# A change to a kernel

A Trainium2 kernel in raw Bass. Each change is traced through the code before it is run; then its result is given, and at the end why.

## The inputs

From the reference program:

~~~python
D_MODEL = 1024
BATCH = 1
SEQ = 1024
DEPTH = 2
GRID_W = 64
CTX_LEN = 256
N_HEADS = 8
QK_NOPE_DIM = 64
QK_ROPE_DIM = 32
QK_HEAD_DIM = QK_NOPE_DIM + QK_ROPE_DIM
V_HEAD_DIM = 64
Q_LORA_RANK = 256
KV_LORA_RANK = 128
MLA_WIDTH = N_HEADS * V_HEAD_DIM
ROPE_AXIS_DIM = QK_ROPE_DIM // 2
ROPE_BASE = 10000.0
Q_BLOCK = 128
FOURIER_GROUPS = 4
FOURIER_GROUP_DIM = 128
FOURIER_WIDTH = FOURIER_GROUPS * FOURIER_GROUP_DIM
MIX_WIDTH = MLA_WIDTH + FOURIER_WIDTH
IN_PROJ_WIDTH = Q_LORA_RANK + KV_LORA_RANK + QK_ROPE_DIM + FOURIER_WIDTH
N_EXPERTS = 16
N_EXPERT_GROUPS = 4
EXPERTS_PER_GROUP = N_EXPERTS // N_EXPERT_GROUPS
TOP_K = 2
D_EXPERT = 256
EXPERT_BLOCK = 128
EPS = 1e-6
kernel_name = "hymba_mla_fnet_grouped_moe_dit"
_drawn_inputs = setup_inputs
def setup_inputs(seed: int = 0) -> dict:
    key = jax.random.key(seed)
    ks = jax.random.split(key, 24)
    D, L, E = D_MODEL, DEPTH, N_EXPERTS
    nrm = lambda k, shape, fan_in: jax.random.normal(k, shape, jnp.float32) * fan_in ** -0.5
    gain = lambda k, shape: 1.0 + 0.02 * jax.random.normal(k, shape, jnp.float32)
    return {
        "x": jax.random.normal(ks[0], (BATCH, SEQ, D), jnp.float32),
        "c": jax.random.normal(ks[1], (BATCH, D), jnp.float32),
        "ctx": jax.random.normal(ks[2], (BATCH, CTX_LEN, D), jnp.float32),
        "c_ctx": jax.random.normal(ks[3], (D,), jnp.float32),
        "w_ada": nrm(ks[4], (L, D, 6 * D), D) * 0.5,
        "b_ada": 0.01 * jax.random.normal(ks[5], (L, 6 * D), jnp.float32),
        "norm_mix": gain(ks[6], (L, D)),
        "norm_ffn": gain(ks[7], (L, D)),
        "w_in": nrm(ks[8], (L, D, IN_PROJ_WIDTH), D),
        "q_a_norm": gain(ks[9], (L, Q_LORA_RANK)),
        "w_q_b": nrm(ks[10], (L, Q_LORA_RANK, N_HEADS * QK_HEAD_DIM), Q_LORA_RANK),
        "kv_a_norm": gain(ks[11], (L, KV_LORA_RANK)),
        "w_kv_b": nrm(ks[12], (L, KV_LORA_RANK, N_HEADS * (QK_NOPE_DIM + V_HEAD_DIM)), KV_LORA_RANK),
        "q_norm": gain(ks[13], (L, QK_HEAD_DIM)),
        "k_norm": gain(ks[14], (L, QK_HEAD_DIM)),
        "w_fourier": nrm(ks[15], (L, FOURIER_GROUPS, FOURIER_GROUP_DIM, FOURIER_GROUP_DIM), FOURIER_GROUP_DIM),
        "w_out": nrm(ks[16], (L, MIX_WIDTH, D), MIX_WIDTH),
        "router_w": nrm(ks[17], (D, E), D),
        "router_bias": 0.01 * jax.random.normal(ks[18], (E,), jnp.float32),
        "w_gate": nrm(ks[19], (L, E, D, D_EXPERT), D),
        "w_up": nrm(ks[20], (L, E, D, D_EXPERT), D),
        "w_down": nrm(ks[21], (L, E, D_EXPERT, D), D_EXPERT),
    }
def setup_inputs(seed=0):
    import zlib
    import numpy as np
    out = dict(_drawn_inputs(seed))
    spreads = {}
    factors = {'ctx': 3.375,
     'norm_mix': 3.587,
     'q_a_norm': 8.0,
     'kv_a_norm': 4.187,
     'q_norm': 8.0,
     'k_norm': 8.0}
    for name, (base, spread) in spreads.items():
        noise = np.random.default_rng([zlib.crc32(name.encode()), seed]).standard_normal(out[name].shape)
        drawn = base * np.exp(spread * noise) if base else spread * noise
        out[name] = __import__('jax').numpy.asarray(drawn.astype(out[name].dtype))
    for name, factor in factors.items():
        out[name] = (out[name] * factor).astype(out[name].dtype)
    return out
~~~

## The kernel

This version passes the check below. Parts that the changes do not touch are left out, as marked.

~~~python
from contextlib import ExitStack
import numpy as np
import concourse.bass as bass
from concourse import mybir
P = 128
D = 1024
KD = D // P
SEQ, CTX = 1024, 256
LAT_TILES, CTX_TILES = SEQ // P, CTX // P
TILES = CTX_TILES + LAT_TILES
TOK = TILES * P
DEPTH = 2
# ... lines 13 to 16 left out
FG, FD = 4, 128
# ... lines 18 to 37 left out
def constant_tile():
# ... lines 39 to 42 left out
    put("ident", np.eye(P))
# ... lines 44 to 75 left out
def build_backbone(nc, x, c, ctx, c_ctx, w_ada, b_ada, norm_mix, norm_ffn, w_in, q_a_norm, w_q_b,
                   kv_a_norm, w_kv_b, q_norm, k_norm, w_fourier, w_out, router_w, router_bias,
                   w_gate, w_up, w_down, cst, tid, out):
    es = ExitStack()
    with es:
        def sb(name, shape, dt=F32):
            return es.enter_context(nc.sbuf_tensor(name, shape, dt))
        def sem(name):
            return es.enter_context(nc.semaphore(name))
        def dram(name, shape, dt=F32):
            return nc.dram_tensor(name, shape, dt, kind="Internal").ap()
        rows_d = dram("rows_d", (DEPTH, 2, 6 * D))
        qT_d = dram("qT_d", (TILES, QK, HEADS * P))
        xmid_d = dram("xmid_d", (TOK, D))
        xnext_d = dram("xnext_d", (TOK, D))
        f_d = dram("f_d", (TOK, D))
        NBMAX = 2 * TOK // P + NE
        ids_d = dram("ids_d", (NBMAX * P, 1), I32)
        yb_d = dram("yb_d", (NBMAX * P, D))
# ... lines 95 to 98 left out
        ident = k("ident")
        KV = sb("KV", [P, 15360])
        ZO = sb("ZO", [P, TILES * FW])
        R1 = sb("R1", [P, 13312])
        R2 = sb("R2", [P, 11776])
        TID = sb("TID", [P, TILES], I32)
        PR = sb("PR", [67, DEPTH, P])
        PCOL = sb("PCOL", [P, DEPTH, 67])
        CR = sb("CR", [KD, 2, P])
        CE = sb("CE", [KD, 2, P])
        SC = sb("SC", [P, KD, 2])
        MOD = sb("MOD", [P, DEPTH, 2, 48])
        ROWS = sb("ROWS", [96, P])
        GN = sb("GN", [P, DEPTH, 2, QK])
        WF = sb("WF", [P, FG * FD])
        FM = sb("FM", [P, 2, FG * FD])
        RW = sb("RW", [P, KD, NE])
# ... lines 116 to 119 left out
        FB = sb("FB", [1, NE], I32)
        BE = sb("BE", [1, NBMAX], I32)
        DST = sb("DST", [P, 2, TILES], I32)
        WT = sb("WT", [P, 2, TILES])
        IDS = sb("IDS", [P, NBMAX], I32)
        IDX = sb("IDX", [P, 4], I32)
        PS = es.enter_context(nc.psum_tensor("PS", [P, 8, 512], F32))
        def bank(b, lo=0, hi=512):
# ... lines 128 to 134 stand in the diff
        wqb = R1[:, 7424:8960].rearrange("p (k n) -> p k n", k=2)
        wkv = R1[:, 8960:9984]
        UV = R1[:, 0:8192].rearrange("p (z g n) -> p z g n", z=2, g=FG)
        FT = R1[:, 8192:13312].rearrange("p (g n) -> p g n", g=FG)
        wout = R1[:, 0:8192].rearrange("p (k n) -> p k n", k=KD)
        def take(sizes):
            o, views = 0, []
            for s in sizes:
                views.append(R2[:, o:o + s])
                o += s
            assert o <= 11776, o
# ... lines 146 to 152 stand in the diff
        dst_ = sem("dve_step")
        ast_ = sem("act_step")
        pst_ = sem("pool_step")
        pool_turns = sem("pool_turns")
        x_in, wb_in = sem("x_in"), sem("wb_in")
        xstd, xrstd, xn_ready, xT_ps, hT_ready = sem("xstd"), sem("xrstd"), sem("xn_ready"), sem("xT_ps"), sem("hT_ready")
        z_ps, c_ps, z_ready, c_ready, cstd = sem("z_ps"), sem("c_ps"), sem("z_ready"), sem("c_ready"), sem("cstd")
        crstd, cn_ready, cTn_ps, cT_ready, qkv_ps = sem("crstd"), sem("cn_ready"), sem("cTn_ps"), sem("cT_ready"), sem("qkv_ps")
        qv_ready, k_ready, kr_ready = sem("qv_ready"), sem("k_ready"), sem("kr_ready")
        wsq, wss, wstd, wg_ready, wr_ready = sem("wsq"), sem("wss"), sem("wstd"), sem("wg_ready"), sem("wr_ready")
        qkT_ps, q_staged, kT_ready, q_stored = sem("qkT_ps"), sem("q_staged"), sem("kT_ready"), sem("q_stored")
        wf_in, fm_ps, fm_ready, y_ready = sem("wf_in"), sem("fm_ps"), sem("fm_ready"), sem("y_ready")
        uv_ps, uv_act, uv_dve, ft_ps, ft_ready = sem("uv_ps"), sem("uv_act"), sem("uv_dve"), sem("ft_ps"), sem("ft_ready")
        qs_in = [sem(f"qs_in{h}") for h in range(HEADS)]
        s_ps, nmax, p_ready, rinv, o_ps, o_ready = (sem("s_ps"), sem("nmax"), sem("p_ready"), sem("rinv"),
                                                    sem("o_ps"), sem("o_ready"))
        pT_ps = [sem(f"pT_ps{i}") for i in range(3)]
        pT_ready = [sem(f"pT_ready{i}") for i in range(3)]
        CS = CTX_TILES * HEADS
        wo_in, rd_in, xd_in = sem("wo_in"), sem("rd_in"), [sem("xd_in0"), sem("xd_in1")]
        o_staged, oT_ps, oT_ready, fx_ready, op_ps = sem("o_staged"), sem("oT_ps"), sem("oT_ready"), sem("fx_ready"), sem("op_ps")
        gx_ready, x1_ready, fstd, f0_ready, f_ready = sem("gx_ready"), sem("x1_ready"), sem("fstd"), sem("f0_ready"), sem("f_ready")
        xm_out, f_out, fT_ps, fTa, fTd, rt_ps = [sem("xm_out0"), sem("xm_out1")], [sem("f_out0"), sem("f_out1")], sem("fT_ps"), sem("fTa"), sem("fTd"), sem("rt_ps")
        rw_in, lexp, M_ready, rk_ps, dest_ready = sem("rw_in"), sem("lexp"), sem("M_ready"), sem("rk_ps"), sem("dest_ready")
        id0_ready, id0_out, ids_out, ids_in, idf_ready, ids_ps, ids_ready = (sem("id0_ready"), sem("id0_out"), sem("ids_out"), sem("ids_in"),
                                                                  sem("idf_ready"), sem("ids_ps"), sem("ids_ready"))
        we_in = [sem("we_in0"), sem("we_in1")]
        idx_ready, xg_in = sem("idx_ready"), [sem("xg_in0"), sem("xg_in1")]
        bT_ps, bTa, bTd, gu_ps, gexp, act_ready, aT_ps, aT_ready, yb_ps, yba, ybd = (
            sem("bT_ps"), sem("bTa"), sem("bTd"), sem("gu_ps"), sem("gexp"), sem("act_ready"), sem("aT_ps"),
            sem("aT_ready"), sem("yb_ps"), sem("yba"), sem("ybd"))
        yb_out = [sem("yb_out0"), sem("yb_out1")]
        g2_in, y_in, xm_in, xo_ready, xo_out = sem("g2_in"), [sem("y_in0"), sem("y_in1")], [sem("xm_in0"), sem("xm_in1")], sem("xo_ready"), [sem("xo_out0"), sem("xo_out1")]
        cmb = sem("cmb")
        block = es.enter_context(nc.Block())
        def ge(eng, s, v):
            if not isinstance(v, int) or v > 0:
                eng.wait_ge(s, v)
# ... lines 191 to 193 left out
            def add(self, ins):
                ins.then_inc(self.s, 1)
                self.n += 1
# ... lines 197 to 201 left out
        def loop(eng, chain, lo, hi, body):
            if chain is None:
                with eng.Fori(lo // 2, hi // 2) as j:
                    body(2 * j, j, 0)
                    body(2 * j + 1, j, 1)
                return
            b0, n0 = chain.base, chain.n
            per = count(chain, body)
            with eng.Fori(lo // 2, hi // 2) as j:
                chain.base = b0 + n0 + (j - lo // 2) * per
                chain.n = 0
                body(2 * j, j, 0)
                body(2 * j + 1, j, 1)
                assert chain.n == per, (chain.n, per)
            chain.base, chain.n = b0, n0 + (hi // 2 - lo // 2) * per
        def count(chain, body):
            return 2 * body.steps
        def mixer_steps(eng, chain, step):
# ... lines 220 to 222 left out
            loop(eng, chain, 2, TILES - 2, step)
# ... lines 224 to 227 left out
        def context_steps(l, attend, ahead):
# ... lines 229 to 233 left out
            ahead(*after[0])
            ahead(*after[1])
# ... lines 236 to 238 left out
        def lat_steps(attend, n, tile, last):
            for h in range(HEADS):
                nxt = None if last and h >= HEADS - 2 else (n + (h >= HEADS - 2), (h + 2) % HEADS, TILES)
                attend(n, h, TILES, tile, nxt)
        (xbuf, xn, hT_, c0, c1, cn, cT_, Wr, Wq, Wg, rt, qst_) = take(
            [D, D, D, CW, CW, 384, 384, 2 * HEADS * QK, 2 * HEADS * QK, 2 * HEADS * QK, 512, HEADS * P])
        csb = [c0, c1]
        hT = hT_.rearrange("p (k n) -> p k n", k=KD)
# ... lines 247 to 255 left out
        xd0, xd1, Ost, mx0, mx1, tg, ff0, ff1, fTb = take([D, D, 512, D, D, D, D, D, D])
        xd, mx = [xd0, xd1], [a.rearrange("p (k n) -> p k n", k=KD) for a in (mx0, mx1)]
        fr = [ff0, ff1]
        fT = fTb.rearrange("p (k n) -> p k n", k=KD)
        xg0, xg1, bt0, bt1, Es, Rs, a0, a1, at0, yo0, yo1 = take([D, D, D, D, DE, DE, DE, DE, DE, D, D])
        xg, bT = [xg0, xg1], [a.rearrange("p (k n) -> p k n", k=KD) for a in (bt0, bt1)]
# ... lines 262 to 264 left out
        G2, ya0, ya1, yb0, yb1, xm0, xm1 = take([2 * D, D, D, D, D, D, D])
# ... lines 266 to 269 left out
        G6v, GSv, GW, NBL, NBI_, PE1, PE2, CB, CB2, IDF, USE, ORD, ORD2 = [R2[:, 2048 + o:2048 + o + n] for o, n in
            ((0, 240), (240, 40), (280, 40), (320, 16), (336, 16), (352, 16), (368, 16), (384, 576), (960, 40), (1000, 128), (1400, 16), (1416, 16), (1432, 16))]
        NBI = NBI_.bitcast(I32)
        IDR = R2[:, 3200:3200 + P].bitcast(I32)
        IDG = R2[:, 3328:3328 + 40]
        def mirrored(n):
            return 3 * (min(n, 20) // 5) + max(0, min(n, 20) % 5 - 2)
        def first_tile(l):
            return 0 if l == 0 else CTX_TILES
        def nblocks(l):
            return 2 * (TILES - first_tile(l)) + NE
        @block.sync
        def _(sp):
            sp.sem_inc(we_in[1], 16)
            sp.sem_inc(q_stored, 16)
            sp.dma_start(CST[:], cst[:, :]).then_inc(cst_in, 16)
            sp.dma_start(CR[:, 0, :], c.rearrange("a (k n) -> (a k) n", k=KD)).then_inc(cin, 16)
            sp.dma_start(CR[:, 1, :], c_ctx.rearrange("(k n) -> k n", k=KD)).then_inc(cin, 16)
            for l in range(DEPTH):
                sp.dma_start(PR[0:48, l, :], b_ada[l].rearrange("(k n) -> k n", n=P)).then_inc(prm_in, 16)
                sp.dma_start(PR[48:56, l, :], norm_mix[l].rearrange("(k n) -> k n", n=P)).then_inc(prm_in, 16)
                sp.dma_start(PR[56:64, l, :], norm_ffn[l].rearrange("(k n) -> k n", n=P)).then_inc(prm_in, 16)
# ... lines 292 to 308 stand in the diff
            sp.dma_start(RW[:], router_w.rearrange("(k p) e -> p k e", p=P)).then_inc(rw_in, 16)
# ... lines 310 to 332 stand in the diff
                def step(t, h, u, cur=True, nxt=True, qkv=True, qt=True, l=l, B=B):
                    if nxt:
                        ge(sp, xn_ready, B + t + 1)
                        if l > 0:
                            src = xnext_d[bass.ds((t + 1) * P, P), :]
                        elif isinstance(t, int) and t + 1 < CTX_TILES:
                            src = ctx[0, (t + 1) * P:(t + 2) * P, :]
                        else:
                            src = x[0, bass.ds((t + 1 - CTX_TILES) * P, P), :]
                        sp.dma_start(xbuf, src).then_inc(x_in, 16)
                    if qt:
                        sp.wait_ge(q_staged, B + t - 1)
                        sp.dma_start(qT_d[bass.ds(t - 2, 1)].rearrange("a d n -> (a d) n"), qst_[0:QK, :]).then_inc(q_stored, 16)
# ... lines 346 to 348 left out
                def qload(n, tile, h):
                    if not isinstance(n, int) or n > QB:
                        sp.wait_ge(s_ps, HEADS * (n - 1) + h + 1)
                    sp.dma_start(QS[0:QK, h, :], qT_d[bass.ds(tile, 1), :, h * P:(h + 1) * P].rearrange("a d n -> (a d) n")
# ... lines 353 to 357 left out
                    for t in range(CTX_TILES):
                        for h in range(HEADS):
                            qload(n0 + t, t, h)
                    n0 += CTX_TILES
                for h in range(HEADS):
                    qload(n0, CTX_TILES, h)
                sp.wait_ge(ft_ps, (12 if l == 0 else 20))
                sp.dma_start(wout, w_out[l].rearrange("(k p) n -> p k n", p=P)).then_inc(wo_in, 16)
# ... lines 366 to 371 stand in the diff
                for s in range(2):
                    sp.dma_start(rowsD[:, s].rearrange("p v n -> p (v n)"),
                                 rows_d[l, s:s + 1, 2 * D:5 * D].to_broadcast([P, 3 * D])).then_inc(rd_in, 16)
                def load_expert(o, u, l=l):
                    e = sp.value_load(EO[0:1, bass.ds(o, 1)], min_val=0, max_val=NE - 1)
                    w = wslot[u]
                    gu = w[:, 0:KD * 2 * DE].rearrange("p (k z n) -> p k z n", k=KD, z=2)
                    for z, src in ((0, w_gate), (1, w_up)):
                        sp.dma_start(gu[:, :, z, :], src[l, bass.ds(e, 1)].rearrange("a (k p) n -> p (a k) n", p=P)
                                     ).then_inc(we_in[u], 16)
                    sp.dma_start(w[:, KD * 2 * DE:].rearrange("p (k n) -> p k n", n=D),
                                 w_down[l, bass.ds(e, 1)].rearrange("a (k p) n -> p (a k) n", p=P)).then_inc(we_in[u], 16)
                DB = 0 if l == 0 else TILES
                def dstep(t, h, u, l=l, DB=DB, t0=t0):
# ... lines 386 to 388 left out
                    if l > 0:
                        src = xnext_d[bass.ds(t * P, P), :]
                    elif isinstance(t, int) and t < CTX_TILES:
                        src = ctx[0, t * P:(t + 1) * P, :]
                    else:
                        src = x[0, bass.ds((t - CTX_TILES) * P, P), :]
                    sp.dma_start(xd[u], src).then_inc(xd_in[u], 16)
                def dstore(t, h, u, DB=DB, t0=t0):
                    d = t + (DB - t0)
                    sp.wait_ge(x1_ready, d + 1)
                    sp.dma_start(xmid_d[bass.ds(t * P, P), :], xd[u]).then_inc(xm_out[u], 16)
                    sp.wait_ge(f_ready, d + 1)
                    sp.dma_start(f_d[bass.ds(t * P, P), :], fr[u]).then_inc(f_out[u], 16)
# ... lines 402 to 409 left out
                loop(sp, None, CTX_TILES, TILES - 2, dboth)
# ... lines 411 to 415 left out
                NB = nblocks(l)
                sp.wait_ge(ids_out, 16 * 2 * dn)
                sp.dma_start(IDR[0:NB, :], ids_d[0:NB * P].rearrange("(b p) a -> b (p a)", p=P)).then_inc(ids_in, 16)
                BB = 0 if l == 0 else nblocks(0)
                load_expert(0, 0)
                load_expert(1, 1)
                def experts(e, h, u, BB=BB):
                    fb = sp.value_load(FB[0:1, bass.ds(e - 1, 1)], min_val=0, max_val=NBMAX)
# ... lines 424 to 429 stand in the diff
                for s in range(2):
                    sp.dma_start(G2[:, s], rows_d[l, s:s + 1, 5 * D:6 * D].to_broadcast([P, D])).then_inc(g2_in, 16)
                def cload(t, h, u, DB=DB, t0=t0):
                    hh = h + (DB - t0) // 2
                    ge(sp, xo_out[u], 16 * hh)
                    sp.dma_start(xm[u], xmid_d[bass.ds(t * P, P), :]).then_inc(xm_in[u], 16)
                def cstore(t, h, u, DB=DB, t0=t0, l=l):
                    sp.wait_ge(xo_ready, t + (DB - t0) + 1)
                    dst = xnext_d[bass.ds(t * P, P), :] if l == 0 else out[0, bass.ds((t - CTX_TILES) * P, P), :]
# ... lines 439 to 444 left out
                loop(sp, None, t0, TILES - 2, cboth)
# ... lines 446 to 452 left out
        def _(pe):
            pe.wait_ge(cst_in, 16)
            pe.wait_ge(prm_in, 16 * 5 * DEPTH)
            pe.wait_ge(csilu, 1)
            for s in range(2):
                mm = pe.transpose(bank(7, 8 * s, 8 * s + 8), CR[:, s, :], ident[0:KD, 0:KD])
            mm.then_inc(cT_ps, 1)
            for l in range(DEPTH):
                mm = pe.transpose(bank(6, P * l, P * l + 67), PR[:, l, :], ident[0:67, 0:67])
# ... lines 462 to 491 stand in the diff
                        ge(pe, z_ready, B + t)
                        for kk in range(KD):
                            mm = pe.matmul(bank(3), hT[:, kk, :], win[:, kk, CW:INW], start=(kk == 0), stop=(kk == KD - 1))
                        mm.then_inc(z_ps, 1)
                        ge(pe, cstd, B + t)
                        for kk in range(KD):
                            mm = pe.matmul(bank(2, 0, CW), hT[:, kk, :], win[:, kk, 0:CW], start=(kk == 0), stop=(kk == KD - 1))
                        mm.then_inc(c_ps, 1)
                    if qt:
                        pe.wait_ge(wr_ready, B + t - 1)
                        for hh in range(2 * HEADS):
                            mm = pe.transpose(PS[0:QK, 4 + hh // 4, (hh % 4) * P:(hh % 4 + 1) * P], W3[2][:, hh, :], ident)
                        mm.then_inc(qkT_ps, 1)
                    if nxt:
                        pe.wait_ge(xn_ready, B + t + 2)
                        for kk in range(KD):
                            mm = pe.transpose(bank(kk // 4, (kk % 4) * P, (kk % 4 + 1) * P), xn[:, kk * P:(kk + 1) * P], ident)
                        mm.then_inc(xT_ps, 1)
                    if qkv:
# ... lines 511 to 514 left out
                        for kk in range(2):
                            pe.matmul(bank(4, 0, 480), cT[:, kk, :], wqb[:, kk, 0:480], start=(kk == 0), stop=(kk == 1))
                        for kk in range(2):
                            pe.matmul(bank(5, 0, 288), cT[:, kk, :], wqb[:, kk, 480:768], start=(kk == 0), stop=(kk == 1))
                        pe.matmul(bank(6), cT[:, 2, :], wkv[:, 0:512], start=True, stop=True)
                        pe.matmul(bank(7), cT[:, 2, :], wkv[:, 512:1024], start=True, stop=True).then_inc(qkv_ps, 1)
                    if cur:
# ... lines 522 to 524 left out
                        for kk in range(3):
                            mm = pe.transpose(bank(5, kk * P, (kk + 1) * P), cn[:, kk * P:(kk + 1) * P], ident)
# ... lines 527 to 534 left out
                for g in range(FG):
# ... lines 536 to 548 left out
                for g in range(FG):
# ... lines 550 to 557 left out
                if l == 0:
                    pe.wait_ge(y_ready, 2)
                    for g in range(FG):
# ... lines 561 to 568 left out
                    for g in range(FG):
# ... lines 570 to 626 left out
                def project(t, u, DB=DB, t0=t0):
# ... lines 628 to 631 left out
                    for half in range(2):
                        for kk in range(KD):
                            mm = pe.matmul(bank(2 * u + half), mx[u][:, kk, :], wout[:, kk, half * 512:(half + 1) * 512],
                                           start=(kk == 0), stop=(kk == KD - 1))
                    mm.then_inc(op_ps, 1)
                def route(t, u, DB=DB, t0=t0):
# ... lines 638 to 641 left out
                    for kk in range(KD):
                        mm = pe.transpose(bank(5 + kk // 4, (kk % 4) * P, (kk % 4 + 1) * P), fr[u][:, kk * P:(kk + 1) * P], ident)
# ... lines 644 to 646 left out
                    for kk in range(KD):
                        mm = pe.matmul(PS[:, 7, bass.ds(t * NE, NE)], fT[:, kk, :], RW[:, kk, :], start=(kk == 0), stop=(kk == KD - 1))
                    mm.then_inc(rt_ps, 1)
                def dstep(t, h, u, first=False, last=False):
                    project(t, u)
                    if not last:
# ... lines 653 to 658 left out
                loop(pe, None, t0 + 2, TILES - 2, dstep)
                dstep(TILES - 2, 0, 0)
                dstep(TILES - 1, 0, 1, last=True)
# ... lines 662 to 666 left out
                NB = nblocks(l)
                pe.wait_ge(idf_ready, l + 1)
                pe.transpose(bank(2, 0, NB), IDF[0:NB, :], ident[0:NB, 0:NB]).then_inc(ids_ps, 1)
                pe.wait_ge(ids_ready, l + 1)
                BB = 0 if l == 0 else nblocks(0)
                def btrans(b, h, u, BB=BB):
# ... lines 673 to 675 left out
                    for kk in range(KD):
                        mm = pe.transpose(bank(kk // 4, (kk % 4) * P, (kk % 4 + 1) * P), xg[u][:, kk * P:(kk + 1) * P], ident)
                    mm.then_inc(bT_ps, 1)
                def gate_up(b, e, u, BB=BB, l=l):
# ... lines 680 to 685 left out
                    for kk in range(KD):
                        mm = pe.matmul(bank(2 + u), bT[u][:, kk, :], KV[:, bass.ds(off + kk * 512, 512)],
                                       start=(kk == 0), stop=(kk == KD - 1))
                    mm.then_inc(gu_ps, 1)
                def down(b, e, u, BB=BB):
                    pe.wait_ge(act_ready, BB + b + 1)
                    ge(pe, aT_ready, BB + b)
                    for kk in range(2):
                        mm = pe.transpose(bank(4, kk * P, (kk + 1) * P), aa[u][:, kk * P:(kk + 1) * P], ident)
# ... lines 695 to 698 left out
                    off = (e % 2) * WSLOT + KD * 2 * DE
                    for half in range(2):
                        for kk in range(2):
                            mm = pe.matmul(bank(5 + half), aT[:, kk, :], KV[:, bass.ds(off + kk * D + half * 512, 512)],
                                           start=(kk == 0), stop=(kk == 1))
                    mm.then_inc(yb_ps, 1)
                def expert_of(b):
                    return pe.value_load(BE[0:1, bass.ds(b, 1)], min_val=0, max_val=NE - 1)
# ... lines 707 to 715 left out
                    btrans(2 * j + 3, j + 1, 1)
                    down(2 * j + 1, e1, 1)
                pair(0)
                with pe.Fori(1, NB // 2 - 1) as j:
                    pair(j)
                e0, e1 = expert_of(NB - 2), expert_of(NB - 1)
                gate_up(NB - 1, e1, 1)
                down(NB - 2, e0, 0)
# ... lines 724 to 729 stand in the diff
            for l in range(DEPTH):
# ... lines 731 to 736 stand in the diff
                        ge(act, wss, B + t - 1)
                        ge(act, xrstd, B + t + 1)
                        act.activation(Wq[:, 0:D], xbuf, ACT.Square, scale=1.0 / 32, accum_out=sm[:, 0:1]).then_inc(ast_, 1)
                        nch = ch.n
                        ch.n += 1
                        ch.wait()
                        act.activation(sm[:, 1:2], sm[:, 0:1], ACT.Sqrt, bias=EPSC[:, 0:1]).then_inc(xstd, 1)
                    if cur:
                        act.wait_ge(z_ps, B + t + 1)
                        act.activation(ZO[:, bass.ds(t * FW, FW)], bank(3), ACT.Copy).then_inc(z_ready, 1)
# ... lines 747 to 749 left out
                        act.activation(csb[u], bank(2, 0, CW), ACT.Copy).then_inc(c_ready, 1)
# ... lines 751 to 756 left out
                    if qt:
                        act.wait_ge(qkT_ps, B + t - 1)
                        ge(act, q_stored, 16 * (B + t - 2) + 16)
                        act.activation(qst[0:QK, 0:4, :].rearrange("p h n -> p (h n)"), PS[0:QK, 4, :], ACT.Copy)
                        act.activation(qst[0:QK, 4:8, :].rearrange("p h n -> p (h n)"), PS[0:QK, 5, :], ACT.Copy).then_inc(q_staged, 1)
                    if qkv:
                        act.wait_ge(qkv_ps, B + t)
                        ge(act, wg_ready, B + t - 1)
                        act.activation(Wr[:, 0:480], bank(4, 0, 480), ACT.Copy).then_inc(ast_, 1)
                        act.activation(Wr[:, 480:768], bank(5, 0, 288), ACT.Copy).then_inc(ast_, 1)
                        act.wait_ge(k_ready, B + t)
                        for i in range(2):
                            ins = act.activation(V[:, bass.ds((t - 1) * 512 + i * 256, 256)].rearrange("p (h d) -> p h d", h=4),
                                                 bank(6 + i).rearrange("p (h d) -> p h d", h=4)[:, :, NOPE:], ACT.Copy)
# ... lines 771 to 781 left out
                for g in range(FG):
                    for r in (0, 4, 2, 1, 3):
                        act.wait_ge(uv_ps, 28 * l + n + 1)
                        act.activation(UV[:, :, g, r:SEQ:8], bank(n % 4, 0, 256).rearrange("p (z m) -> p z m", z=2),
                                       ACT.Copy).then_inc(uv_act, 1)
                        n += 1
                for m in range(8):
# ... lines 789 to 793 left out
                    act.activation(FT[:, g, CTX + chk * 512:CTX + (chk + 1) * 512], bank(4 + m % 4), ACT.Copy).then_inc(ft_ready, 1)
                if l == 0:
                    for g in range(FG):
                        for i in range(2):
                            act.wait_ge(uv_ps, n + 1)
                            act.wait_ge(ft_ps, 8)
                            act.activation(UV[:, :, g, i:CTX:2], bank(n % 4, 0, 256).rearrange("p (z m) -> p z m", z=2),
                                           ACT.Copy, scale=2.0).then_inc(uv_act, 1)
                            n += 1
                def soft(n, h, nk):
# ... lines 804 to 806 left out
                    act.activation(pr[h % 2][:, 0:nk * P], PS[:, b:b + 3, :].rearrange("p b n -> p (b n)")[:, 0:nk * P], ACT.Exp,
                                   bias=sm[:, 50 + h % 2:51 + h % 2], scale=SCALE, accum_out=sm[:, 52 + h % 2:53 + h % 2]
                                   ).then_inc(p_ready, 1)
                def attend(n, h, nk, tile, nxt):
                    s = HEADS * n + h
                    if nk > 4:
                        act.wait_ge(pT_ps[1], s + 1 - CS)
                        act.activation(pT[h % 2][:, 4:8, :].rearrange("p j n -> p (j n)"), bank(7), ACT.Copy).then_inc(pT_ready[1], 1)
                    act.wait_ge(rinv, s + 1)
                    act.wait_ge(o_ps, s + 1)
                    act.activation(ZO[:, bass.ds(tile * 512 + h * VDIM, VDIM)], bank(7, 0, VDIM), ACT.Copy,
# ... lines 818 to 821 left out
                with act.Fori(0, LAT_TILES - 1) as j:
# ... lines 823 to 825 left out
                def oev(t, u, DB=DB, t0=t0):
# ... lines 827 to 829 left out
                    act.activation(mx[u][:, 0:4, :].rearrange("p k n -> p (k n)"), bank(4), ACT.Copy).then_inc(oT_ready, 1)
# ... lines 831 to 838 left out
                def fTev(t, u, DB=DB, t0=t0):
# ... lines 840 to 842 left out
                    act.activation(fT[:, 0:4, :].rearrange("p k n -> p (k n)"), bank(5), ACT.Copy).then_inc(fTa, 1)
# ... lines 844 to 873 left out
                def bev(b, u, BB=BB):
                    act.wait_ge(bT_ps, BB + b + 1)
                    ge(act, gu_ps, BB + b - 1)
                    act.activation(bT[u][:, 0:4, :].rearrange("p k n -> p (k n)"), bank(0), ACT.Copy).then_inc(bTa, 1)
# ... lines 878 to 881 left out
                def yev(b, h, u, BB=BB):
                    act.wait_ge(yb_ps, BB + b + 1)
                    ge(act, yb_out[u], 16 * (h + BB // 2))
                    act.activation(yo[u][:, 0:512], bank(5), ACT.Copy).then_inc(yba, 1)
                    act.wait_ge(yba, BB + b + 1)
                    act.wait_ge(ybd, BB + b + 1)
                    act.dma_start(yb_d[bass.ds(b * P, P), :], yo[u]).then_inc(yb_out[u], 16)
# ... lines 889 to 905 left out
        def _(pool):
# ... lines 907 to 911 left out
            for l in range(DEPTH):
                B = TILES * l
                t0 = first_tile(l)
                if l == 0:
                    pool.wait_ge(gn_in, 16 * 2 * DEPTH)
                def step(t, h, u, cur=True, nxt=True, qkv=True, qt=True, B=B, l=l):
                    if nxt:
# ... lines 919 to 922 left out
                        pool.tensor_scalar(xn, xbuf, sm[:, 2:3], None, ALU.mult).then_inc(xn_ready, 1)
                    if cur:
# ... lines 925 to 929 left out
                        pool.tensor_scalar(cn[:, QR:384], csb[u][:, QR:384], sm[:, 9:10], None, ALU.mult).then_inc(cn_ready, 1)
                    if qkv:
# ... lines 932 to 935 left out
                        pool.tensor_copy(W4[0][:, 1, :, NOPE:QK],
                                         csb[1 - u][:, 384:CW].unsqueeze(1).to_broadcast([P, HEADS, ROPE])).then_inc(kr_ready, 1)
# ... lines 938 to 950 left out
                def stage(t, u, DB=DB, t0=t0):
# ... lines 952 to 954 left out
                    pool.tensor_copy(Ost, ZO[:, bass.ds(t * 512, 512)]).then_inc(o_staged, 1)
                    ge(pool, op_ps, d - 1)
                    carry()
                    pool.tensor_copy(mx[u][:, 4:8, :], FT[:, :, bass.ds(t * P, P)]).then_inc(fx_ready, 1)
# ... lines 959 to 967 left out
                def dpool(t, h, u, last=False):
                    if not last:
# ... lines 970 to 974 left out
                loop(pool, None, t0 + 2, TILES - 2, dpool)
                dpool(TILES - 2, TILES // 2 - 1, 0)
                dpool(TILES - 1, TILES // 2 - 1, 1, last=True)
# ... lines 978 to 984 left out
                for kk in range(2):
                    for t in range(t0, TILES):
                        pool.indirect_dma_start(ids_d, bass.IndirectOffsetOnAxis(ap=DST[:, kk, t:t + 1], axis=0),
                                                TID[:, t:t + 1], None).then_inc(ids_out, 16)
                NB = nblocks(l)
                BB = 0 if l == 0 else nblocks(0)
                pool.wait_ge(ids_ready, l + 1)
                def gather(b, h, u, BB=BB):
# ... lines 993 to 996 left out
                    pool.tensor_copy(IDX[:, u:u + 1], IDS[:, bass.ds(b, 1)]).then_inc(idx_ready, 1)
                    pool.wait_ge(idx_ready, BB + b + 1)
                    carry()
                    pool.indirect_dma_start(xg[u], None, f_d, bass.IndirectOffsetOnAxis(ap=IDX[:, u:u + 1], axis=0)).then_inc(xg_in[u], 16)
                gather(0, 0, 0)
                gather(1, 0, 1)
                loop(pool, None, 2, NB, gather)
                pool.wait_ge(yb_ps, BB + NB)
                for u in range(2):
                    pool.wait_ge(yb_out[u], 16 * (BB + NB) // 2)
                def cg(t, h, u, DB=DB, t0=t0):
# ... lines 1008 to 1012 left out
                    for kk in range(2):
                        pool.tensor_copy(IDX[:, 2 * kk + u:2 * kk + u + 1], DST[:, kk, bass.ds(t, 1)]).then_inc(pst_, 1)
# ... lines 1015 to 1017 left out
                    for kk, dst in enumerate((ya[u], yb[u])):
                        pool.indirect_dma_start(dst, None, yb_d, bass.IndirectOffsetOnAxis(ap=IDX[:, 2 * kk + u:2 * kk + u + 1], axis=0)
# ... lines 1020 to 1024 left out
                loop(pool, pc, CTX_TILES, TILES, cg)
# ... lines 1026 to 1028 left out
        def _(dve):
            ch = Chain(dve, dst_)
            ch(dve.memset(EPSC[:], EPS))
            dve.wait_ge(cexp, 1)
            ch(dve.tensor_scalar(CE[:], CE[:], 1.0, None, ALU.add))
            ch(dve.reciprocal(CE[:], CE[:]))
            dve.tensor_tensor(CR[:], CR[:], CE[:], ALU.mult).then_inc(csilu, 1)
            dve.wait_ge(cT_ps, 1)
            dve.tensor_copy(SC[:].rearrange("p k s -> p s k"), bank(7, 0, 16).rearrange("p (s k) -> p s k", s=2)).then_inc(sc_ready, 1)
# ... lines 1038 to 1060 stand in the diff
                def step(t, h, u, cur=True, nxt=True, qkv=True, qt=True, B=B, l=l):
                    if nxt:
                        dve.wait_ge(xstd, B + t + 2)
                        ge(dve, xn_ready, B + t + 1)
                        dve.reciprocal(sm[:, 2:3], sm[:, 1:2]).then_inc(xrstd, 1)
                    if cur:
                        dve.wait_ge(cstd, B + t + 1)
                        ge(dve, cn_ready, B + t)
                        dve.reciprocal(sm[:, 8:10], sm[:, 6:8]).then_inc(crstd, 1)
                    if qt:
                        dve.wait_ge(qkT_ps, B + t - 1)
                        for i in range(2):
                            ins = dve.tensor_copy(kT[0:QK, 4 * i:4 * i + 4, bass.ds((t - 2) * P, P)],
                                                  PS[0:QK, 6 + i, :].rearrange("p (h n) -> p h n", h=4))
                        ins.then_inc(kT_ready, 1)
                    if nxt:
# ... lines 1077 to 1079 left out
                        for kk in range(KD):
                            ins = dve.tensor_scalar(hT[:, kk, :], bank(kk // 4, (kk % 4) * P, (kk % 4 + 1) * P),
                                                    MOD[:, l, s, 8 + kk:9 + kk], MOD[:, l, s, kk:kk + 1], ALU.mult, ALU.add)
# ... lines 1083 to 1091 left out
                    if cur:
                        dve.wait_ge(cTn_ps, B + t + 1)
                        ge(dve, qkv_ps, B + t)
                        for kk in range(3):
                            ins = dve.tensor_scalar(cT[:, kk, :], bank(5, kk * P, (kk + 1) * P), PCOL[:, l, 64 + kk:65 + kk], None, ALU.mult)
                        ins.then_inc(cT_ready, 1)
                    if qkv:
# ... lines 1099 to 1103 left out
                        ch(dve.tensor_tensor(W3[2], W3[2], sm[:, 32:48].unsqueeze(2).to_broadcast([P, 2 * HEADS, QK]), ALU.mult))
                        rot = W3[2][:, :, NOPE:QK]
                        rcos = CST[:, bass.ds(_AT["rc"][0] + (t - 1) * ROPE, ROPE)]
                        rsin = CST[:, bass.ds(_AT["rs"][0] + (t - 1) * ROPE, ROPE)]
# ... lines 1108 to 1110 left out
                        for q in range(2):
                            for a in range(2):
                                ch.add(dve.tensor_tensor(t4[:, :, a, q, :], r4[:, :, a, 1 - q, :],
                                                         s4[:, a, q, :].unsqueeze(1).to_broadcast([P, 2 * HEADS, 8]), ALU.mult))
                        ch.wait()
                        ch(dve.tensor_tensor(rot, rot, rcos.unsqueeze(1).to_broadcast([P, 2 * HEADS, ROPE]), ALU.mult))
# ... lines 1117 to 1134 left out
                for o, src, sg, add in ((4, 1024, rh, 0), (5, 1536, rh, 1024), (6, 1024, -rh, 0)):
                    ch.add(dve.scalar_tensor_tensor(Yf[:, o * 512:(o + 1) * 512], z[:, src:src + 512], sg, Fd[:, add:add + 512], ALU.mult, ALU.add))
                ch(dve.scalar_tensor_tensor(Yf[:, 7 * 512:], z[:, 1536:2048], rh, Fd[:, 1024:1536], ALU.mult, ALU.subtract))
                dve.sem_inc(y_ready, 1)
                n = 0
                for g in range(FG):
                    for r in (0, 4, 2, 1, 3):
                        dve.wait_ge(uv_ps, 28 * l + n + 1)
                        dve.wait_ge(uv_act, 28 * l + n + 1)
                        if r not in (0, 4):
                            src = bank(n % 4, 0, 256).rearrange("p (z m) -> p z m", z=2)
                            for zz in range(2):
                                ins = dve.tensor_scalar(UV[:, zz, g, 8 - r:SEQ:8][:, ::-1], src[:, zz, :], (1.0, -1.0)[zz], None, ALU.mult)
# ... lines 1148 to 1164 left out
                def vmax(n, h, nk):
# ... lines 1166 to 1169 left out
                    dve.tensor_scalar(sm[:, 50 + h % 2:51 + h % 2], sm[:, 48 + h % 2:49 + h % 2], -SCALE, None, ALU.mult).then_inc(nmax, 1)
# ... lines 1171 to 1192 left out
                def gated(t, u, DB=DB, t0=t0):
                    d = t + (DB - t0)
                    s = 1 if isinstance(t, int) and t < CTX_TILES else 0
                    dve.wait_ge(op_ps, d + 1)
                    ge(dve, fstd, d)
                    ge(dve, x1_ready, d)
                    dve.tensor_tensor(tg.rearrange("p (a n) -> p a n", a=2), PS[:, 2 * u:2 * u + 2, :],
                                      rowsD[:, s, 0, :].rearrange("p (a n) -> p a n", a=2), ALU.mult).then_inc(gx_ready, 1)
# ... lines 1201 to 1206 left out
                def dvd(t, h, u, last=False, first=False, DB=DB, t0=t0):
# ... lines 1208 to 1212 left out
                    dve.scalar_tensor_tensor(fr[u], xd[u], sm[:, 2:3], rowsD[:, s, 2, :], ALU.mult, ALU.mult).then_inc(f0_ready, 1)
# ... lines 1214 to 1326 left out
                def silu(b, u, BB=BB):
# ... lines 1328 to 1333 left out
                    dve.tensor_tensor(aa[u], Rs, up, ALU.mult).then_inc(act_ready, 1)
# ... lines 1335 to 1338 left out
                def yevd(b, h, u, BB=BB):
                    dve.wait_ge(yb_ps, BB + b + 1)
                    ge(dve, yb_out[u], 16 * (h + BB // 2))
                    dve.tensor_copy(yo[u][:, 512:D], bank(6)).then_inc(ybd, 1)
# ... lines 1343 to 1366 left out
                def comb(t, h, u, DB=DB, t0=t0):
# ... lines 1368 to 1374 left out
                    dve.tensor_tensor(xm[u], xm[u], ya[u], ALU.add).then_inc(xo_ready, 1)
                    dve.wait_ge(xo_ready, t + (DB - t0) + 1)
# ... lines 1377 to 1400 left out
~~~

## The check

Each version is built for the chip and then run in the instruction-level simulator with its race detector on. The run must end, and the outputs must be finite and agree with the reference within bounds. A version can fail by a data race, a semaphore race, a deadlock, NaN or inf, wrong values, a read of memory that it has not written, or a refusal by the build. The simulator fills memory that was never written with NaN and refuses most reads of bytes that still belong to an earlier tile.

## Change 1, to the kernel above

~~~diff
--- before.py
+++ after.py
@@ -128,7 +128,9 @@
             return PS[:, b, lo:hi]
         kT = KV[:, 0:HEADS * TOK].rearrange("p (h n) -> p h n", h=HEADS)
         V = KV[:, 10240:15360]
-        wada = [KV[:, 4096 * u:4096 * (u + 1)].rearrange("p (k n) -> p k n", k=KD) for u in range(2)]
+        ADP = 6 * D // 512
+        wada = [KV[:, 4096 * u:4096 * (u + 1)].rearrange("p (k n) -> p k n", k=KD) for u in range(3)]
+        arow = [R2[0:2, 10240 + 512 * u:10752 + 512 * u] for u in range(3)]
         wslot = [KV[:, WSLOT * u:WSLOT * (u + 1)] for u in range(2)]
         rowsD = KV[:, 9216:15360].rearrange("p (s v n) -> p s v n", s=2, v=3)
         win = R1[:, 0:KD * INW].rearrange("p (k n) -> p k n", k=KD)
@@ -146,7 +148,8 @@
             return views
         cst_in, cin, prm_in, gn_in = sem("cst_in"), sem("cin"), sem("prm_in"), sem("gn_in")
         cexp, csilu, cT_ps, sc_ready = sem("cexp"), sem("csilu"), sem("cT_ps"), sem("sc_ready")
-        ada_in = [sem("ada_in0"), sem("ada_in1")]
+        ada_in = [sem(f"ada_in{u}") for u in range(3)]
+        arow_ready, arow_out, raw_in, raw_ps = sem("arow_ready"), [sem(f"arow_out{u}") for u in range(3)], sem("raw_in"), sem("raw_ps")
         ada_mm, mod_done, rows_ps, rows_ready, rows_out = (sem("ada_mm"), sem("mod_done"), sem("rows_ps"),
                                                            sem("rows_ready"), sem("rows_out"))
         prm_ps, prm_ready = sem("prm_ps"), sem("prm_ready")
@@ -292,17 +295,6 @@
                 sp.dma_start(PR[64:66, l, :], q_a_norm[l].rearrange("(k n) -> k n", n=P)).then_inc(prm_in, 16)
                 sp.dma_start(PR[66:67, l, :], kv_a_norm[l].rearrange("(k n) -> k n", n=P)).then_inc(prm_in, 16)
             for l in range(DEPTH):
-                def ada(t, h, u, l=l):
-                    ge(sp, ada_mm, 12 * l + t - 1)
-                    sp.dma_start(wada[u], w_ada[l].rearrange("(k p) n -> p k n", p=P)[:, :, bass.ds(t * 512, 512)]
-                                 ).then_inc(ada_in[u], 16)
-                if l == 0:
-                    ada(0, 0, 0)
-                    ada(1, 0, 1)
-                    loop(sp, None, 2, 12, ada)
-                else:
-                    loop(sp, None, 0, 12, ada)
-            for l in range(DEPTH):
                 sp.dma_start(GN[:, l, 0, :], q_norm[l:l + 1, :].to_broadcast([P, QK])).then_inc(gn_in, 16)
                 sp.dma_start(GN[:, l, 1, :], k_norm[l:l + 1, :].to_broadcast([P, QK])).then_inc(gn_in, 16)
             sp.dma_start(TID[:], tid[:, :]).then_inc(rw_in, 16)
@@ -310,23 +302,23 @@
             sp.dma_start(RB[:], router_bias.rearrange("(a e) -> a e", a=1).to_broadcast([P, NE])).then_inc(rw_in, 16)
             sp.wait_ge(id0_ready, 1)
             sp.dma_start(ids_d.rearrange("(b p) a -> b (p a)", p=P), IDR[0:NBMAX, :]).then_inc(id0_out, 16)
+            def mixer_weights(l):
+                sp.dma_start(WF[:].rearrange("p (g d) -> p g d", g=FG), w_fourier[l].rearrange("g c d -> c g d")).then_inc(wf_in, 16)
+                sp.dma_start(win, w_in[l].rearrange("(k p) n -> p k n", p=P)).then_inc(wb_in, 16)
+                sp.dma_start(wqb, w_q_b[l].rearrange("(k p) n -> p k n", p=P)).then_inc(wb_in, 16)
+                sp.dma_start(wkv, w_kv_b[l]).then_inc(wb_in, 16)
             for l in range(DEPTH):
                 B = TILES * l
                 t0 = first_tile(l)
+                if l == 0:
+                    mixer_weights(0)
+                for u in range(3):
+                    sp.wait_ge(arow_out[u], 16 * (ADP // 3) * (l + 1))
                 if l > 0:
-                    ge(sp, xo_ready, TILES)
-                    sp.wait_ge(op_ps, TILES)
-                if l == 0:
-                    sp.wait_ge(rows_ready, 1)
-                    sp.dma_start(rows_d[0].rearrange("s (j n) -> (s j) n", n=P), ROWS[:]).then_inc(rows_out, 16)
                     sp.wait_ge(rows_out, 16)
-                    sp.wait_ge(rows_ready, 2)
-                    sp.dma_start(rows_d[1].rearrange("s (j n) -> (s j) n", n=P), ROWS[:]).then_inc(rows_out, 16)
-                    sp.wait_ge(rows_out, 32)
-                sp.dma_start(win, w_in[l].rearrange("(k p) n -> p k n", p=P)).then_inc(wb_in, 16)
-                sp.dma_start(wqb, w_q_b[l].rearrange("(k p) n -> p k n", p=P)).then_inc(wb_in, 16)
-                sp.dma_start(wkv, w_kv_b[l]).then_inc(wb_in, 16)
-                sp.dma_start(WF[:].rearrange("p (g d) -> p g d", g=FG), w_fourier[l].rearrange("g c d -> c g d")).then_inc(wf_in, 16)
+                sp.dma_start(ROWS[:], rows_d[l].rearrange("s (j n) -> (s j) n", n=P)).then_inc(raw_in, 16)
+                sp.wait_ge(rows_ready, l + 1)
+                sp.dma_start(rows_d[l].rearrange("s (j n) -> (s j) n", n=P), ROWS[:]).then_inc(rows_out, 16)
                 if l > 0:
                     sp.wait_ge(xo_out[0], 16 * TILES // 2)
                     sp.wait_ge(xo_out[1], 16 * TILES // 2)
@@ -366,6 +358,7 @@
                 with sp.Fori(1, LAT_TILES) as j:
                     for h in range(HEADS):
                         qload(j + n0, j + CTX_TILES, h)
+                sp.wait_ge(rows_out, 16 * (l + 1))
                 nq = n0 + LAT_TILES
                 sp.wait_ge(o_ps, HEADS * nq)
                 sp.wait_ge(o_ready, HEADS * nq)
@@ -424,6 +417,8 @@
                     sp.wait_ge(yb_ps, fb + BB)
                     load_expert(e, u)
                 loop(sp, None, 2, NE, experts)
+                if l == 0:
+                    mixer_weights(1)
                 sp.wait_ge(yb_ps, BB + NB)
                 sp.wait_ge(yb_out[0], 16 * (BB + NB) // 2)
                 sp.wait_ge(yb_out[1], 16 * (BB + NB) // 2)
@@ -462,30 +457,27 @@
             mm.then_inc(prm_ps, 1)
             pe.wait_ge(sc_ready, 1)
             for l in range(DEPTH):
-                def ada(t, h, u, l=l):
-                    pe.wait_ge(ada_in[u], 16 * (h + 6 * l + 1))
-                    for j in range(4):
-                        for kk in range(KD):
-                            mm = pe.matmul(PS[:, 5, bass.ds(l * 96 + t * 8 + 2 * j, 2)], wada[u][:, kk, j * P:(j + 1) * P],
-                                           SC[:, kk, :], start=(kk == 0), stop=(kk == KD - 1))
-                    mm.then_inc(ada_mm, 1)
-                loop(pe, None, 0, 12, ada)
-            for l in range(DEPTH):
-                pe.wait_ge(mod_done, l + 1)
-                pe.transpose(PS[0:96, 3 + l, 0:P], MOD[:, l].rearrange("p s j -> p (s j)"), ident).then_inc(rows_ps, 1)
-            for l in range(DEPTH):
                 B = TILES * l
                 t0 = first_tile(l)
-                if l == 0:
-                    pe.wait_ge(rows_ready, 2)
-                pe.wait_ge(wf_in, 16 * (l + 1))
                 if l > 0:
                     pe.wait_ge(yba, nblocks(0))
                     pe.wait_ge(ybd, nblocks(0))
+                with pe.Fori(0, ADP // 3) as j:
+                    for u in range(3):
+                        pe.wait_ge(ada_in[u], 16 * (j + (ADP // 3 * l + 1)))
+                        for kk in range(KD):
+                            mm = pe.matmul(PS[0:2, u, :], SC[:, kk, :], wada[u][:, kk, :], start=(kk == 0), stop=(kk == KD - 1))
+                        mm.then_inc(ada_mm, 1)
+                pe.wait_ge(raw_in, 16 * (l + 1))
+                pe.transpose(PS[:, 3, 0:96], ROWS[:], ident[0:96, 0:96]).then_inc(raw_ps, 1)
+                pe.wait_ge(mod_done, l + 1)
+                pe.transpose(PS[0:96, 4, 0:P], MOD[:, l].rearrange("p s j -> p (s j)"), ident).then_inc(rows_ps, 1)
+                pe.wait_ge(wf_in, 16 * (l + 1))
                 pe.matmul(bank(6), k("cc"), WF[:], start=True, stop=True)
                 pe.matmul(bank(7), k("nsc"), WF[:], start=True, stop=True).then_inc(fm_ps, 1)
                 pe.wait_ge(fm_ready, l + 1)
                 pe.wait_ge(wb_in, 48 * (l + 1))
+                pe.wait_ge(rows_ready, l + 1)
                 def step(t, h, u, cur=True, nxt=True, qkv=True, qt=True, B=B):
                     if cur:
                         pe.wait_ge(hT_ready, B + t + 1)
@@ -724,6 +716,10 @@
                 down(NB - 1, e1, 1)
         @block.scalar
         def _(act):
+            def ada_load(l, t, u):
+                act.dma_start(wada[u], w_ada[l].rearrange("(k p) n -> p k n", p=P)[:, :, bass.ds(t * 512, 512)]).then_inc(ada_in[u], 16)
+            for u in range(3):
+                ada_load(0, u, u)
             act.wait_ge(dst_, 1)
             act.wait_ge(cin, 32)
             act.activation(CE[:], CR[:], ACT.Exp, scale=-1.0).then_inc(cexp, 1)
@@ -731,6 +727,22 @@
                 B = TILES * l
                 t0 = first_tile(l)
                 ch = Chain(act, ast_) if l == 0 else ch
+                if l > 0:
+                    act.wait_ge(yb_ps, nblocks(0))
+                    for u in range(3):
+                        ada_load(l, u, u)
+                def ada(j, ahead, l=l):
+                    for u in range(3):
+                        act.wait_ge(ada_mm, 3 * j + (ADP * l + u + 1))
+                        if ahead:
+                            ada_load(l, 3 * j + (u + 3), u)
+                        act.wait_ge(arow_out[u], 16 * (j + ADP // 3 * l))
+                        act.activation(arow[u], PS[0:2, u, :], ACT.Copy).then_inc(arow_ready, 1)
+                        act.wait_ge(arow_ready, 3 * j + (ADP * l + u + 1))
+                        act.dma_start(rows_d[l, :, bass.ds((3 * j + u) * 512, 512)], arow[u]).then_inc(arow_out[u], 16)
+                with act.Fori(0, ADP // 3 - 1) as j:
+                    ada(j, True)
+                ada(ADP // 3 - 1, False)
                 def step(t, h, u, cur=True, nxt=True, qkv=True, qt=True, B=B, l=l):
                     if nxt:
                         act.wait_ge(x_in, 16 * (B + t + 2))
@@ -1038,23 +1050,18 @@
             dve.wait_ge(prm_ps, 1)
             ch(dve.tensor_copy(PCOL[:], bank(6, 0, 2 * P).rearrange("p (l n) -> p l n", l=2)[:, :, 0:67]))
             for l in range(DEPTH):
-                dve.wait_ge(ada_mm, 12 * DEPTH)
-                src = bank(5, 96 * l, 96 * (l + 1)).rearrange("p (j s) -> p s j", s=2)
+                B = TILES * l
+                t0 = first_tile(l)
+                dve.wait_ge(raw_ps, l + 1)
+                src = bank(3, 0, 96).rearrange("p (s j) -> p s j", s=2)
                 ch(dve.tensor_tensor(MOD[:, l], src, PCOL[:, l, 0:48].unsqueeze(1).to_broadcast([P, 2, 48]), ALU.add))
                 for lo, w in ((8, 48), (32, 56)):
                     v = MOD[:, l, :, lo:lo + 8]
-                    last = dve.scalar_tensor_tensor(v, v, 1.0, PCOL[:, l, w:w + 8].unsqueeze(1).to_broadcast([P, 2, 8]), ALU.add, ALU.mult)
-                    ch.add(last)
+                    ch.add(dve.scalar_tensor_tensor(v, v, 1.0, PCOL[:, l, w:w + 8].unsqueeze(1).to_broadcast([P, 2, 8]), ALU.add, ALU.mult))
                 ch.wait()
                 dve.sem_inc(mod_done, 1)
-            for l in range(DEPTH):
                 dve.wait_ge(rows_ps, l + 1)
-                if l:
-                    dve.wait_ge(rows_out, 16)
-                dve.tensor_copy(ROWS[:], PS[0:96, 3 + l, 0:P]).then_inc(rows_ready, 1)
-            for l in range(DEPTH):
-                B = TILES * l
-                t0 = first_tile(l)
+                dve.tensor_copy(ROWS[:], PS[0:96, 4, 0:P]).then_inc(rows_ready, 1)
                 dve.wait_ge(fm_ps, l + 1)
                 dve.tensor_copy(FM[:, 0, :], bank(6))
                 dve.tensor_copy(FM[:, 1, :], bank(7)).then_inc(fm_ready, 1)
~~~

### Trace

1. The hunks in the diff's order.
- Views: `ADP` = 12; `wada` gets three KV slots of 4096 columns; `arow` is three `[2,512]` views of R2 columns 10240 to 11776.
- Semaphores: `ada_in` grows to 3; `arow_ready`, `arow_out` x3, `raw_in` and `raw_ps` are new.
- SP: the old `ada` loads go; `mixer_weights(l)` writes WF and R1; `arow_out` waits, then the ROWS load (`raw_in`) and its store (`rows_out`).
- SP: a `rows_out` wait is added before `rowsD`; `mixer_weights(1)` moves after layer 0's expert loads.
- PE: matmuls of SC by `wada[u]` into `PS[0:2, u, :]`; ROWS transposed to bank 3, MOD to bank 4; a `rows_ready` wait.
- ACT: issues the w_ada loads, copies banks 0 to 2 into `arow`, and stores to `rows_d`.
- DVE: reads bank 3 into MOD and bank 4 into ROWS, now per layer.

2. Shapes. `SC[:, kk, :]` is `[128,2]` stationary and `wada[u][:, kk, :]` is `[128,512]` moving. The output is `[2,512]` fp32, exactly one bank, as the Trainium skill's PSUM page requires. The ROWS load `(s j) n` gives `[96,128]`; its transpose is `[128,96]`, and the `p (s j) -> p s j` view matches MOD. The ACT copy reads PSUM into SBUF, which is legal. These operands close.

3. Does `wada` overlap something live in KV? Three slots take columns 0 to 12288 of 15360. In layer 1 ACT first runs `act.wait_ge(yb_ps, nblocks(0))`, so the PE has finished every expert matmul that reads KV. The later kT and V writes follow PE results that come after the ada loop in PE order. Closed for the printed readers.

4. Does `arow` overlap R2's other tenants? The mixer views end with `qst_` at 9792 to 10816, so `arow[0]` and the start of `arow[1]` share bytes with it. In layer 0 SP waits for all `arow_out` before the ROWS load; that load leads through `raw_ps`, `mod_done` and `rows_ready` to `pe.wait_ge(rows_ready, l + 1)`, ahead of any `qkT_ps`. ACT writes `qst` only after `qkT_ps`. In the combine phase the views reach 2048 + 6*1024 = 8192, below 10240. Expert views end at 7424. Closed.

5. Do the `mixer_weights(1)` DMAs overwrite R1 while layer 0 reads it? SP earlier runs `sp.wait_ge(ids_out, 16 * 2 * dn)`. Those scatters need destinations for every tile, hence routing results for every tile, which the PE produces after the `project` calls that read wout. FT's copies reach the PE through `fx_ready`. WF's last reader is `fm_ps`, much earlier. The printed lines show no later R1 reader.

6. Rows in DRAM and ROWS. Per slot, `arow_out[u]` reaches 16*4 = 64 in layer 0 and 128 in layer 1; SP waits `16 * (ADP // 3) * (l + 1)`, the same numbers. The ROWS store waits `rows_ready` l+1. Layer 1's ROWS load waits `rows_out` 16, so the old store has finished. `rowsD` waits `16 * (l + 1)`. Closed.

7. Wada slot reuse. For trip j and slot u, ACT runs `act.wait_ge(ada_mm, 3 * j + (ADP * l + u + 1))` before loading tile 3j+u+3. With j=0, u=0, l=0 that is 1: the first tile's matmuls are complete. For j=2, u=2 it is 9, and tile 11 is loaded. The final call loads nothing. In layer 1 the base is 12. The PE's waits are `ada_in[u]` 16, 32, 48, 64, then 80 on; each slot has one load in flight. The KV side closes.

8. Arow reuse. ACT waits `arow_out[u]` 16*(j + 4l) before writing: 0 at j=0, 16 at j=1, 48 at j=3. The store is issued after `arow_ready` 3j+u+1. Closed.

9. PSUM bank reuse: what holds the PE's trip j+1 write of bank u until ACT has read trip j? The PE's only wait in the loop is `pe.wait_ge(ada_in[u], 16 * (j + (ADP // 3 * l + 1)))`. There is no wait on `arow_ready` or `arow_out`. At j=1, u=0, l=0 it waits for 32, which comes from the load of tile 3.

10. ACT's order for j=0, u=0 is: wait `ada_mm` 1; `ada_load(l, 3, 0)`; wait `arow_out[0]` 0; `act.activation(arow[u], PS[0:2, u, :], ACT.Copy)`. The load that raises `ada_in[0]` to 32 is therefore issued before the activation reading bank 0. Its completion says nothing about an activation later in the queue.

11. Could a neighbour supply the edge? The u=1 load is issued after `act.wait_ge(arow_ready, 1)`, so it orders bank 0's read before the PE's matmul into bank 1 of the next trip. The PE writes bank 0 of trip 1 before reaching that wait. For u=1, `ada_in[1]` again comes from a load issued before bank 1's own read; u=2 likewise. The preceding PE wait, on `ada_in[2]` 16 in trip 0, is satisfied by a prologue load. No path remains. The middle trip j=2 has the same form, and layer 1 repeats it.

12. The accesses share bank u and quadrant 0: a TensorE write against a ScalarE read. The Trainium skill's PSUM page says hardware does not arbitrate this and that semaphores must guard a bank and quadrant. The 2 MiB load will usually outlast the small copy, but that is timing, not order. After the last trip, later writers of banks 0 to 2 follow `rows_ready`, behind `arow_out`, and are safe.

13. Deadlock: ACT's layer 0 loads precede every wait; layer 1's need only `yb_ps`. SP waits on `arow_out`, which needs PE and ACT, neither of which waits on SP's later lines inside the ada loop. No cycle appears. Added semaphores number seven.

14. Weighing: the remaining accesses found closing lines. The unordered pair on banks 0 to 2 recurs from layer 0's second ada trip, before any output exists. The doubt is only whether the detector judges by order or by the timing met. The forecast is a data race on the ada PSUM banks.

Verdict before the run: it fails with a data race (chance of passing: 14 in 100).

### Result

The version failed with a data race.

~~~text
PsumBankConflict: PSUM bank conflict (core 0): PE WRITE(PS) and the earlier Activation READ(PS) both use PSUM bank 0, partitions 0-31, and nothing orders them: the earlier instruction is Activation instruction #6 and engine PE is only synchronized with Activation instructions through #4.
Prior Instruction I-5614 : ACT Activation wait:S[arow_out0]>=R[Activation_tmp_5611] out=[dt.float32@R2_set+10240:[[11776, 2], [1, 512]]] in=[dt.float32@PS_set:[[4096, 2], [1, 512]], 0, 1, 0] func=ActivationFunctionType.Copy  update:S[arow_ready]++1
Current Instruction I-982 :  PE Matmult wait:S[ada_in0]>=R[PE_tmp_979] out=[dt.float32@PS_set:[[4096, 2], [1, 512]]] in=[dt.float32@KV_set:[[15360, 128], [1, 512]], dt.float32@SC_set:[[16, 128], [1, 2]]] start_tensor_calc=True stop_tensor_calc=False tile_size=(128, 32) tile_position=(0, 0) 
~~~

## Trying a fix

Steps 9 to 11 found this: the PE write of `PS` bank 0 waits only on `ada_in0`, whose load precedes Activation #6, the bank 0 READ; PE is synchronized through #4. The load must follow `arow_ready`, so `ada_in[u]` also reports the copy; banks 1 and 2 share the line.

~~~diff
--- before.py
+++ after.py
@@ -735,9 +735,9 @@
                     for u in range(3):
                         act.wait_ge(ada_mm, 3 * j + (ADP * l + u + 1))
-                        if ahead:
-                            ada_load(l, 3 * j + (u + 3), u)
                         act.wait_ge(arow_out[u], 16 * (j + ADP // 3 * l))
                         act.activation(arow[u], PS[0:2, u, :], ACT.Copy).then_inc(arow_ready, 1)
                         act.wait_ge(arow_ready, 3 * j + (ADP * l + u + 1))
+                        if ahead:
+                            ada_load(l, 3 * j + (u + 3), u)
                         act.dma_start(rows_d[l, :, bass.ds((3 * j + u) * 512, 512)], arow[u]).then_inc(arow_out[u], 16)
                 with act.Fori(0, ADP // 3 - 1) as j:
~~~

Each load for trip j+1 is now issued after the finished copy of bank u, so the PE's existing `ada_in[u]` wait orders its write behind that read. The load still follows `ada_mm`, and no count, semaphore or buffer changes. ACT's waits need only the PE's current trip and older stores, so no cycle forms. The remaining risk is a second fault at the layer boundary, where KV and R1 are refilled earlier and some readers are left out. Chance of passing: 79 in 100.

The patched version passed the check.

The run confirms the order from the copy of bank u through `ada_in[u]`; the patched version was not run on a chip. It cures the fault but adds more order than needed: each prefetch now also waits for the copy and the slot's previous row store, giving up that overlap. "The load must follow `arow_ready`" is too strong: a PE wait on the previous trip's `arow_ready` would also do. "ACT's waits need only" omits ACT's own copy.

## Why change 1 failed

In the kernel before the change every group of ada matmuls wrote its own columns of bank 5, and DVE read after `ada_mm` reached `12 * DEPTH`, so no ada matmul wrote the bank after DVE began to read it.

The deciding rule, on the Trainium skill's PSUM page, is that two engines need an order on one bank and quadrant. Hardware does not arbitrate, so a chip could return wrong data; the long load may usually hide it (not run).

The trace in hindsight. Steps 9 to 11 decided it.

Step 13 is false where it says "ACT's layer 0 loads precede every wait". Three do; the other nine follow `ada_mm` waits. "layer 1's need only `yb_ps`" likewise holds for three of twelve. The conclusion of no cycle stands.

Step 3's "Closed for the printed readers" leaves out DVE's reads of `rowsD` (KV from 9216), which `wada[2]` (8192 to 12288) overlaps. Step 5 rests partly on left-out routing lines. The patched version leaves both places unchanged and passes in the simulator. The doubt in step 14, order or timing, is settled: the detector reports missing order.

To carry over. When matmuls are moved to rotating PSUM banks, check that the reader's completion is ordered before the PE rewrites a bank, by a direct wait or through a chain of waits; a semaphore from a DMA that the reader's engine issued before its read does not give that order.
